# A change to a kernel

A Trainium2 kernel in Tile for eight cores. Each change is traced through the code before it is run; then its result is given, and at the end why.

## The inputs

From the reference program:

~~~python
D_MODEL = 1024
BATCH = 1
SEQ = 512
DEPTH = 2
GRID_W = 64
CTX_LEN = 256
HEAD_DIM = 64
NA_HEADS = 8
NA_WIDTH = NA_HEADS * HEAD_DIM
WIN_R = 8
WIN_C = 16
GQA_Q_HEADS = 8
GQA_KV_HEADS = 2
GQA_GROUP = GQA_Q_HEADS // GQA_KV_HEADS
GQA_WIDTH = GQA_Q_HEADS * HEAD_DIM
GQA_KV_WIDTH = GQA_KV_HEADS * HEAD_DIM
Q_BLOCK = 128
ROPE_THETA = 10000.0
ROT_AXIS = HEAD_DIM // 2
EPS = 1e-6
SPLIT_SIZES = (NA_WIDTH, NA_WIDTH, GQA_KV_WIDTH, GQA_KV_WIDTH,
               NA_WIDTH, GQA_WIDTH, NA_WIDTH, GQA_WIDTH, D_MODEL, D_MODEL)
KV_COLS = 2 * NA_WIDTH + 2 * GQA_KV_WIDTH
IN_COLS = sum(SPLIT_SIZES)
kernel_name = "hybrid_na_gqa_prefix_dit"
_drawn_inputs = setup_float32
def setup_float32(seed: int = 0) -> dict:
    key = jax.random.key(0)
    ks = jax.random.split(key, 16)
    f32 = jnp.float32
    nrm = lambda k, shape, s: jax.random.normal(k, shape, f32) * s
    return {
        "x": nrm(ks[0], (BATCH, SEQ, D_MODEL), 1.0),
        "c": nrm(ks[1], (BATCH, D_MODEL), 1.0),
        "ctx": nrm(ks[2], (BATCH, CTX_LEN, D_MODEL), 1.0),
        "c_ctx": nrm(ks[3], (D_MODEL,), 1.0),
        "w_ada": nrm(ks[4], (DEPTH, D_MODEL, 3 * D_MODEL), D_MODEL ** -0.5),
        "b_ada": nrm(ks[5], (DEPTH, 3 * D_MODEL), 0.02),
        "norm_g": 1.0 + nrm(ks[6], (DEPTH, D_MODEL), 0.05),
        "w_in": nrm(ks[7], (DEPTH, D_MODEL, IN_COLS), D_MODEL ** -0.5),
        "q_norm_a": 1.0 + nrm(ks[8], (DEPTH, HEAD_DIM), 0.05),
        "k_norm_a": 1.0 + nrm(ks[9], (DEPTH, HEAD_DIM), 0.05),
        "q_norm_b": 1.0 + nrm(ks[10], (DEPTH, HEAD_DIM), 0.05),
        "k_norm_b": 1.0 + nrm(ks[11], (DEPTH, HEAD_DIM), 0.05),
        "rpb": nrm(ks[12], (DEPTH, NA_HEADS, 2 * WIN_R - 1, 2 * WIN_C - 1), 0.1),
        "w_o_a": nrm(ks[13], (DEPTH, NA_WIDTH, D_MODEL), NA_WIDTH ** -0.5),
        "w_o_b": nrm(ks[14], (DEPTH, GQA_WIDTH, D_MODEL), GQA_WIDTH ** -0.5),
        "w_out": nrm(ks[15], (DEPTH, D_MODEL, D_MODEL), D_MODEL ** -0.5),
    }
def setup_float32(seed=0):
    import zlib
    import numpy as np
    out = dict(_drawn_inputs(seed))
    spreads = {}
    factors = {'b_ada': 3.645,
     'norm_g': 3.98,
     'q_norm_a': 8.0,
     'k_norm_a': 8.0,
     'q_norm_b': 8.0,
     'k_norm_b': 8.0,
     'rpb': 8.0}
    for name, (base, spread) in spreads.items():
        noise = np.random.default_rng([zlib.crc32(name.encode()), seed]).standard_normal(out[name].shape)
        drawn = base * np.exp(spread * noise) if base else spread * noise
        out[name] = __import__('jax').numpy.asarray(drawn.astype(out[name].dtype))
    for name, factor in factors.items():
        out[name] = (out[name] * factor).astype(out[name].dtype)
    return out
def setup_inputs():
    return {k: jnp.asarray(v).astype(jnp.bfloat16) for k, v in setup_float32(0).items()}
~~~

## The kernel

This version passes the check below. Lines that stand in the diff are not repeated here, as marked.

~~~python
import numpy as np
import ml_dtypes
import concourse.tile as tile
import concourse.bass as bass
from concourse import mybir
AF = mybir.ActivationFunctionType
OP = mybir.AluOpType
AX = mybir.AxisListType
BF, F32, F32R, F16 = mybir.dt.bfloat16, mybir.dt.float32, mybir.dt.float32r, mybir.dt.float16
ALL = ("core_a", "core_b", "hbm")
G = [list(range(8))]
SL = [(0, 3), (1, 5), (3, 7), (5, 8)]
XL = [(0, 4), (0, 6), (2, 8), (4, 8)]
XO = [0, 4, 10, 16]
NEG = -1e30
LO, HI, FULL = slice(0, 64), slice(64, 128), slice(0, 128)
def input_shard_spec():
    return {
        "ctx": (None, ALL, None),
        "w_ada": (None, None, ALL),
        "b_ada": (None, ALL),
        "rpb": (None, ALL, None, None),
    }
def _tables():
    cst = np.zeros((128, 512), np.float32)
    cst[:, 0:128] = np.eye(128)
    cst[:, 128:256] = 1.0 / 1024
    cst[0:64, 256:320] = 1.0 / 64
    cst[64:128, 320:384] = 1.0 / 64
    cst[0:64, 384:448] = np.eye(64)
    for h in range(2):
        for a in range(2):
            for j in range(16):
                cst[64 + a * 32 + h * 16 + j, 384 + 64 + h * 32 + a * 16 + j] = 1.0
    cst = cst.astype(ml_dtypes.bfloat16)
    tok = np.arange(512)
    col = (tok // 64) * 8 + tok % 8
    row = (tok % 64) // 8
    inv = 1.0 / (10000.0 ** (np.arange(16, dtype=np.float32) / 16))
    rope = np.zeros((64, 2, 512), np.float32)
    for a, pos in enumerate((row, col)):
        ang = pos[None, :].astype(np.float32) * inv[:, None].astype(np.float32)
        for h in range(2):
            s = slice(h * 32 + a * 16, h * 32 + a * 16 + 16)
            rope[s, 0] = np.cos(ang)
            rope[s, 1] = np.sin(ang) if h == 0 else -np.sin(ang)
    rope = rope.reshape(64, 2, 8, 2, 32).transpose(0, 1, 3, 2, 4).reshape(64, 2, 2, 256)
    p = np.arange(128)
    kc0 = (p // 64) * 8 + p % 8
    mask = np.full((128, 20, 8), NEG, np.float32)
    for kt in range(4):
        for s in range(*XL[kt]):
            qc = s * 8 + np.arange(8)
            cs = np.clip(qc - 8, 0, 48)
            kc = 16 * kt + kc0
            ok = (kc[:, None] >= cs[None]) & (kc[:, None] < cs[None] + 16)
            mask[:, XO[kt] + s - XL[kt][0], :] = np.where(ok, 0.0, NEG)
    return cst, np.ascontiguousarray(rope), mask.reshape(128, 160).astype(ml_dtypes.bfloat16)
def kernel(tc, ins, outs):
    nc = tc.nc
    v, sc, gp, pe = nc.vector, nc.scalar, nc.gpsimd, nc.tensor
    out = outs[0]
    x, c, ctx, c_ctx = ins["x"], ins["c"], ins["ctx"], ins["c_ctx"]
    w_ada, b_ada, norm_g, w_in = ins["w_ada"], ins["b_ada"], ins["norm_g"], ins["w_in"]
    pid = nc.partition_id()
    cst_np, rope_np, mask_np = _tables()
    cst_d = nc.inline_tensor(cst_np, name="cst_d")
    rope_d = nc.inline_tensor(rope_np, name="rope_d")
    mask_d = nc.inline_tensor(mask_np, name="mask_d")
    zero_d = nc.inline_tensor(np.zeros((2, 512), ml_dtypes.bfloat16), name="zero_d")
    rscr = nc.dram_tensor("rscr", (2, 512), BF, kind="Internal")
    escr = nc.dram_tensor("escr", (2, 16, 15, 32), BF, kind="Internal")
    with tc.sbuf_pool(name="sb", bufs=1) as sb, tc.psum_pool(name="psA", bufs=1) as psA, \
            tc.psum_pool(name="psB", bufs=4) as psB, tc.manual_schedule():
        sc.preload_act_table_set("natural_log_exp_and_others")
        def wide(tag):
            return psA.tile([128, 1024], F32, name=tag)
        def bank():
            return psB.tile([128, 512], F32, name="B")
        def T(shape, dt, name):
            return sb.tile(shape, dt, name=name)
        cv2 = T([128, 2, 8], BF, "cv2")
        wada = T([128, 2, 8, 384], BF, "wada")
        wsrc = w_ada.rearrange("l (p k) c -> l p k c", p=128)
        cst = T([128, 512], BF, "cst")
        rows = T([32, 128], BF, "rows")
        rows2 = T([4, 128], BF, "rows2")
        xn = T([64, 1024], BF, "xn")
        cn = T([32, 1024], BF, "cn")
# ... lines 90 to 107 stand in the diff
        WOUT = T([128, 8, 1024], BF, "WOUT")
        COLS = {"k": [(0, 1, 64), (1024, 4, 64)], "q": [(1280, 1, 64), (1792, 1, 64)],
                "v": [(512, 1, 64), (1152, 4, 64)], "z": [(2304, 1, 64), (2816, 1, 64)],
                "g": [(3328, 1, 128), (4352, 1, 128)]}
        def load_win(l, names):
            for nm in names:
                for i, (base, div, n) in enumerate(COLS[nm]):
                    off = (pid // div if div > 1 else pid) * n + base
                    nc.sync.dma_start(out=WC[nm][:, :, i * n:i * n + n],
                                      in_=w_in[l, :, bass.ds(off, n)].rearrange("(k p) c -> p k c", p=128))
        def conv(nm, e):
            if nm in "kq":
                e.tensor_copy(WF[nm][:, :, 0:64], WC[nm][:, :, 0:64])
                for h in range(2):
                    e.tensor_copy(WF[nm][:, :, 64 + 32 * h:96 + 32 * h].rearrange("p k (a j) -> p k a j", a=2),
                                  WC[nm][:, :, 64:128].rearrange("p k (a h j) -> p k h a j", a=2, h=2)[:, :, h])
            else:
                e.tensor_copy(WF[nm][:], WC[nm][:])
        def load_wo(l):
            for i in range(2):
                hs = slice(4 * i, 4 * i + 4)
                nc.sync.dma_start(out=WO[0:64, hs], in_=ins["w_o_a"][l].rearrange("(h p) c -> p h c", p=64)[:, hs])
                nc.sync.dma_start(out=WO[64:128, hs], in_=ins["w_o_b"][l].rearrange("(h p) c -> p h c", p=64)[:, hs])
            for i in range(4):
                hs = slice(2 * i, 2 * i + 2)
                nc.sync.dma_start(out=WOUT[:, hs], in_=ins["w_out"][l].rearrange("(k p) c -> p k c", p=128)[:, hs])
        load_win(0, "kq")
# ... lines 135 to 149 stand in the diff
        XT = T([128, 8, 96], F32, "XT")
        QA, KA, QB, KB = (T([128, 768], F32R, n) for n in ("QA", "KA", "QB", "KB"))
        VA = T([128, 6, 128], F16, "VA")
        VB = T([128, 6, 128], F16, "VB")
        BIAS = T([128, 20, 8, 8], BF, "BIAS")
        MOD = [T([128, 8, 6], F32, f"MOD{l}") for l in range(2)]
        HF = [T([128, 8 * n, 8], F32R, f"HF{n}") for n in (64, 32)]
        AT = [T([128, 8, 96], F16, f"AT{l}") for l in range(2)]
        TG = [T([128, 8, 2, 96], F16, f"TG{l}") for l in range(2)]
# ... lines 159 to 167 stand in the diff
        sqk = [T([128, 512], F32R, f"sqk{i}") for i in range(2)]
        rq = [T([128, 512], F32, f"rq{i}") for i in range(2)]
        nb = [T([128, 512], F32, f"nb{i}") for i in range(2)]
        pt = [T([128, 512], F16, f"pt{i}") for i in range(6)]
# ... lines 172 to 177 stand in the diff
        att = T([128, 768], F16, "att")
        tg = [T([128, 8, 2, n], F16, f"tg{n}") for n in (64, 32)]
        sg = [T([128, 512], F32, f"sg{i}") for i in range(2)]
        t1 = [t[:] for t in sg]
        m1 = [T([128, 4, 96], F16, f"m1{i}") for i in range(2)]
        m2 = [T([128, 4, 96], F16, f"m2{i}") for i in range(2)]
        mg = T([128, 8, 96], F16, "mg")
        xf = T([128, 8, 64], BF, "xf")
        xo = T([128, 512], BF, "xo")
        cs_ = T([128, 2, 8], F32, "cs_")
        ce = T([128, 2, 8], F32, "ce")
        chl = T([128, 4, 8], F16, "chl")
# ... lines 190 to 201 stand in the diff
        gp.memset(zt[:], 1.0)
        gp.tensor_copy(KA[64:65, :], zt[64:65, :])
        gp.tensor_copy(KB[0:1, :], zt[0:1, :])
        shared = [t[:] for t in MOD + HF + AT + TG + [OUT_]]
        with tc.collective(replica_groups=G, shared_outs=shared, sems=20) as cc:
            sems = iter(cc.sems)
            def bcast(dst, src, **kw):
                s = next(sems)
                inc = cc.remote_dma_broadcast_einops(dst, src, remote_sem=s, **kw)
                cc.wait_inc(s, inc, acquire=[dst])
            mods = {}
            def mod_part(l):
                mp = bank()[:, 0:12].rearrange("p (b q) -> p b q", b=3)
                for b in range(3):
                    for k in range(8):
                        pe.matmul(mp[:, b], lhsT=wada[:, l, k, b * 128:b * 128 + 128], rhs=chl[:, :, k],
                                  start=(k == 0), stop=(k == 7))
                mm = T([128, 3, 4], F32, f"mm{l}")
                my = T([128, 3, 2], F32, f"my{l}")
                v.tensor_copy(mm[:], mp)
                v.tensor_tensor(out=my[:], in0=mm[:, :, 0:2], in1=mm[:, :, 2:4], op=OP.add)
                v.tensor_tensor(out=my[:], in0=my[:], in1=vec[:, 16 + 3 * l:19 + 3 * l].unsqueeze(2).to_broadcast([128, 3, 2]), op=OP.add)
                bcast(MOD[l][:], my[:].rearrange("p a b -> p (a b)"), repeat="R p f -> S p R f")
            def mod_use(l):
                md = MOD[l][:].rearrange("p r (b q) -> p (r b) q", q=2)
                gs = T([128, 8, 2], F32, f"gs{l}")
                v.scalar_tensor_tensor(gs[:], md[:, 8:16], 1.0, vec[:, 8 * l:8 * l + 8].unsqueeze(2).to_broadcast([128, 8, 2]), op0=OP.add, op1=OP.mult)
# ... lines 229 to 236 stand in the diff
            pe.matmul(pr[:, 0:4], lhsT=rows2[:], rhs=ident[0:4, 0:4], start=True, stop=True)
            qb_ = T([128, 4], BF, "qb_")
            xps = wide("OA")[:].rearrange("p (b t) -> p b t", b=8)
            for b in range(8):
                pe.matmul(xps[:, b, 0:64], lhsT=xn[:, b * 128:b * 128 + 128], rhs=ident[0:64, 0:64], start=True, stop=True)
# ... lines 242 to 247 stand in the diff
            v.tensor_scalar(qkv[:, 0:2], pr2[:, 0:2], 0.125, None, op0=OP.mult)
            v.tensor_copy(qkv[:, 2:4], pr2[:, 2:4])
            def norm_h(l):
                ms = bank()
                for k in range(8):
                    pe.matmul(ms[:, 0:96], lhsT=on1024, rhs=sq[:, k], start=(k == 0), stop=(k == 7))
                sc.activation(rs[:], ms[:, 0:96], AF.Ln, bias=eps[:])
                sc.activation(rs[:], rs[:], AF.Exp, scale=-0.5)
                for s, n in ((slice(64, 96), 32), (slice(0, 64), 64)):
                    v.tensor_tensor(out=ht[:, :, s], in0=XT[:, :, s], in1=rs[:, s].unsqueeze(1).to_broadcast([128, 8, n]), op=OP.mult)
                if l == 0:
                    mod_use(0)
                sh, gs, gt = mods[l]
                for q, s in ((1, slice(64, 96)), (0, slice(0, 64))):
                    for b in range(8):
                        d = hf[q][:].rearrange("p t b -> p b t")[:, b]
                        if b in (2, 5, 7):
                            sc.activation(d, ht[:, b, s], AF.Identity, scale=gs[:, b, q:q + 1], bias=sh[:, b, q:q + 1])
                        else:
                            v.tensor_scalar(d, ht[:, b, s], gs[:, b, q:q + 1], sh[:, b, q:q + 1], op0=OP.mult, op1=OP.add)
                bcast(hv[1].rearrange("p R t b -> p R (t b)"), hf[1][:].rearrange("p t b -> p (t b)"), repeat="R p f -> S p R f")
                for i in range(2):
                    ts = slice(32 * i, 32 * i + 32)
                    bcast(hv[0][:, :, ts].rearrange("p R t b -> p R (t b)"), hf[0][:, ts].rearrange("p t b -> p (t b)"), repeat="R p f -> S p R f")
            def bias_tables(l):
                for kt in range(4):
                    s0, s1 = SL[kt]
                    o = XO[kt] + s0 - XL[kt][0]
                    n = s1 - s0
                    hi = 32 - (s0 - (2 * kt - 1)) * 8
# ... lines 278 to 298 stand in the diff
                rc = lambda k: HF[1][:, :, k]
                rx = lambda i: (lambda k: hv[0][:, :, 32 * i:32 * i + 32, k])
                rfull = lambda k: HF[0][:, :, k]
                xi = lambda t, i: t.rearrange("p (R t) -> p R t", R=8)
                def kq_bank(rhs, q):
                    ps = bank()
                    px(ps[:, 0:256], "k", rhs)
                    if q:
                        px(ps[:, 256:512], "q", rhs)
                    return ps
                def chain1(ps, n, i):
                    sc.activation(sqk[i % 2][:, 0:n], ps[:, 0:n], AF.Square)
                    ss = bank()
                    pe.matmul(ss[:, 0:n], lhsT=bd64, rhs=sqk[i % 2][:, 0:n], start=True, stop=True)
                    sc.activation(rq[i % 2][:, 0:n], ss[:, 0:n], AF.Ln, bias=eps[:])
                    sc.activation(rq[i % 2][:, 0:n], rq[i % 2][:, 0:n], AF.Exp, scale=-0.5)
                KQ = ((KA, KB, 2 + l, slice(0, 256)), (QA, QB, l, slice(256, 512)))
                def scale(dst, ps, r, cols, gi, part):
                    v.scalar_tensor_tensor(dst, ps[part, cols], qkv[part, gi:gi + 1], r[part, cols], op0=OP.mult, op1=OP.mult)
                def scale3(dst, ps, r, cols, gi, part):
                    v3 = lambda t: t.rearrange("p (R t) -> p R t", R=8)
# ... lines 320 to 333 stand in the diff
                    n2 = nb[i][:].rearrange("p (a t) -> p a t", a=2)
                    cos = lambda s: rope[s, 0, i].unsqueeze(1).to_broadcast([s.stop - s.start, 2, 256])
                    sin = lambda s: rope[s, 1, i].unsqueeze(1).to_broadcast([s.stop - s.start, 2, 256])
                    o2 = lambda t: t.rearrange("p (a t) -> p a t", a=2)
# ... lines 338 to 391 stand in the diff
                    q = QA[0:64, qt * 128:qt * 128 + 128]
                    pe.matmul(ps[:, 0:n], lhsT=q, rhs=KA[0:64, ks[0] * 64:ks[0] * 64 + n], start=True, stop=False)
                    for i, s in enumerate(ks):
                        kt, half = s // 2, s % 2
                        o = XO[kt] + 2 * qt - XL[kt][0]
                        pe.matmul(ps[:, i * 64:i * 64 + 64], lhsT=BIAS[:, o:o + 2].rearrange("p a b c -> p (a b c)"),
# ... lines 398 to 418 stand in the diff
                        ps = bank()
                        q = QB[64:128, t * 128:t * 128 + 128]
                        pe.matmul(ps[:], lhsT=q, rhs=KB[64:128, 0:512], start=True, stop=True)
# ... lines 422 to 429 stand in the diff
                        s0, s1 = SL[kt]
                        o = XO[kt] + s0 - XL[kt][0]
                        probs(i, QA, KA, kt, s0 * 64, s1 * 64, BIAS[:, o:o + s1 - s0].rearrange("p a b c -> p (a b c)"))
                    else:
                        probs(i, QA, KA, kt, 0, 512, None)
                def pva(i):
                    kt = KTS[i]
                    s0, s1 = SL[kt] if kt < 4 else (0, 8)
                    pe.matmul(oa[:, s0 * 64:s1 * 64], lhsT=VA[:, kt], rhs=pt[i][:, 0:(s1 - s0) * 64], start=(i == 0), stop=(i == 5))
                def pb(i):
# ... lines 440 to 466 stand in the diff
                        pe.matmul(mr[0:1, t * 128:t * 128 + 128], lhsT=mc[:, t:t + 1], rhs=ident, start=True, stop=True)
                    sc.activation(QA[64:65, 512:768], mr[0:1, 0:256], AF.Copy, scale=-1.0)
                    sc.activation(QB[0:1, 512:768], mr[0:1, 256:512], AF.Copy, scale=-1.0)
                    for i in range(2):
                        st = bank()
# ... lines 472 to 477 stand in the diff
                pb(0)
                pb(1)
                for i in range(6):
                    if i + 2 < 6:
                        pb(i + 2)
# ... lines 483 to 512 stand in the diff
                    for h in range(8):
                        for i, r in ((0, LO), (1, HI)):
                            pe.matmul(oo[i][:, b, 0:n], lhsT=WO[r, h, b * 128:b * 128 + 128], rhs=AT[l][r, h, 0:n], start=(h == 0), stop=(h == 7))
                    if b % 4 == 3:
                        i = b // 4
                        bs = slice(4 * i, 4 * i + 4)
                        v.tensor_tensor(out=m1[i][:, :, 0:n], in0=oo[0][:, bs, 0:n], in1=TG[l][:, bs, 0, 0:n], op=OP.mult)
# ... lines 520 to 534 stand in the diff
                        v.scalar_tensor_tensor(XT[:, b, s], ot[:, s], gt[:, b, q:q + 1], XT[:, b, s], op0=OP.mult, op1=OP.add)
                    if l == 0:
                        sc.activation(sq[:, b], XT[:, b], AF.Square)
                    else:
                        sc.activation(xf[:, b], XT[:, b, 0:64], AF.Copy)
                        if b % 4 == 3:
                            i = b // 4
                            fp = bank()
                            for j in range(4):
                                pe.matmul(fp[64 * i:64 * i + 64, j * 128:j * 128 + 128], lhsT=xf[:, 4 * i + j], rhs=ident, start=True, stop=True)
                            v.tensor_copy(xo[64 * i:64 * i + 64], fp[64 * i:64 * i + 64, :])
# ... lines 546 to 552 stand in the diff
        for i in range(2):
            ov = out[0, :, 512 * i:512 * i + 512].rearrange("(r s c) d -> r c s d", r=8, s=8)
            for r in range(8):
                (nc.sync if r % 2 else nc.scalar).dma_start(out=ov[r], in_=OUT[i][r * 8:r * 8 + 8])
~~~

## The check

Each version is built for the chip and then run in the instruction-level simulator with its race detector on. The run must end, and the outputs must be finite and agree with the reference within bounds. A version can fail by a data race, a semaphore race, a deadlock, NaN or inf, wrong values, a read of memory that it has not written, or a refusal by the build. The simulator fills memory that was never written with NaN and refuses most reads of bytes that still belong to an earlier tile. Tile gives a tile its slot at its first write; tiles of one tag take their slots in the order in which the code first writes them, while other ready work may be reordered; a deadlock over slots is found when the kernel is built.

## Change 1, to the kernel above

~~~diff
--- before.py
+++ after.py
@@ -90,18 +90,19 @@
         nc.sync.dma_start(out=cv2[:, 0, :], in_=c[0, :].rearrange("(p k) -> p k", p=128))
         nc.scalar.dma_start(out=cv2[:, 1, :], in_=c_ctx[:].rearrange("(p k) -> p k", p=128))
         nc.sync.dma_start(out=wada[:, 0, 0:4], in_=wsrc[0, :, 0:4])
-        nc.scalar.dma_start(out=cst[:], in_=cst_d[:, :])
         nc.sync.dma_start(out=wada[:, 0, 4:8], in_=wsrc[0, :, 4:8])
         v.memset(rows[:], 0.0)
         nc.scalar.dma_start(out=rows[16:22, :], in_=b_ada[:, :].flatten().rearrange("(r p) -> r p", p=128))
         nc.scalar.dma_start(out=rows[0:16, :], in_=norm_g[:, :].flatten().rearrange("(r p) -> r p", p=128))
-        nc.scalar.dma_start(out=cn[:], in_=ctx[0])
+        nc.scalar.dma_start(out=cst[:], in_=cst_d[:, :])
         nc.sync.dma_start(out=xn[:], in_=x[0].rearrange("(r c) d -> r c d", c=64)[:, bass.ds(pid * 8, 8), :])
-        for r0, nm in ((0, "q_norm_"), (2, "k_norm_")):
-            for i in range(2):
-                nc.scalar.dma_start(out=rows2[r0:r0 + 2, 64 * i:64 * i + 64], in_=ins[nm + "ab"[i]][:, :])
-        nc.scalar.dma_start(out=rscr[:, :], in_=zero_d[:, :])
-        nc.scalar.dma_start(out=rscr[:, 8:473], in_=ins["rpb"][:, 0].rearrange("l a b -> l (a b)"))
+        def late_loads():
+            nc.scalar.dma_start(out=cn[:], in_=ctx[0])
+            nc.scalar.dma_start(out=rscr[:, :], in_=zero_d[:, :])
+            nc.scalar.dma_start(out=rscr[:, 8:473], in_=ins["rpb"][:, 0].rearrange("l a b -> l (a b)"))
+            for r0, nm in ((0, "q_norm_"), (2, "k_norm_")):
+                for i in range(2):
+                    nc.scalar.dma_start(out=rows2[r0:r0 + 2, 64 * i:64 * i + 64], in_=ins[nm + "ab"[i]][:, :])
         WC = {n: T([128, 8, w], BF, "WC" + n) for n, w in (("k", 128), ("q", 128), ("v", 128), ("z", 128), ("g", 256))}
         WF = {n: T([128, 8, w], F32R, "WF" + n) for n, w in (("k", 128), ("q", 128), ("v", 128), ("z", 128), ("g", 256))}
         WO = T([128, 8, 1024], BF, "WO")
@@ -135,15 +136,11 @@
         rope = T([128, 2, 2, 256], F32, "rope")
         mask = T([128, 20, 8], BF, "mask")
         TB = [T([128, 8, 32], BF, f"TB{l}") for l in range(2)]
-        nc.sync.dma_start(out=rope[64:128], in_=rope_d[:, :, :, :])
-        nc.sync.dma_start(out=mask[:], in_=mask_d[:, :].rearrange("p (s c) -> p s c", c=8))
-        for l in range(2):
-            nc.scalar.dma_start(out=escr[l], in_=bass.AP(rscr, l * 512, [[1, 16], [31, 15], [1, 32]]))
         def load_tb(l):
             for g2 in range(2):
                 nc.sync.dma_start(out=TB[l][g2 * 64:g2 * 64 + 64].rearrange("p a b -> p (a b)"),
                                   in_=bass.AP(escr, (l * 16 + g2 * 8) * 480, [[32, 8], [480, 8], [1, 256]]))
-        cf = T([128, 256], F32R, "cf")
+        cf = T([128, 128], F32R, "cf")
         eps = T([128, 1], F32, "eps")
         vec = T([128, 32], F32, "vec")
         qkv = T([128, 4], F32, "qkv")
@@ -159,9 +156,9 @@
         OUT_ = T([128, 8, 512], BF, "OUT")
         OUT = [OUT_[64 * i:64 * i + 64] for i in range(2)]
         hv = [HF[q][:].rearrange("p (R t) b -> p R t b", R=8) for q in range(2)]
-        ident, on1024, bd64 = cst[:, 0:128], cf[:, 0:128], cf[:, 128:256]
+        ident, on1024, bd64 = cst[:, 0:128], cst[:, 128:256], cf[:]
         zt = T([128, 768], F32, "zt")
-        sq = T([128, 8, 96], F32R, "sq")
+        sq = T([128, 8, 96], BF, "sq")
         rs = T([128, 96], F32, "rs")
         ht = T([128, 8, 96], F32, "ht")
         hf = [T([128, n, 8], F32R, f"hf{n}") for n in (64, 32)]
@@ -172,6 +169,7 @@
         mm_ = T([128, 4], F32, "mm_")
         ma, mb, mc = (T([128, 4], BF, n) for n in ("ma", "mb", "mc"))
         mbc = T([128, 4], BF, "mbc")
+        vt = T([128, 768], F16, "vt")
         sz = T([128, 768], F32, "sz")
         lnd = T([128, 768], F32, "lnd")
         t2 = [lnd[:, 0:512], zt[:, 0:512]]
@@ -190,12 +188,13 @@
         v.memset(eps[:], 1e-6)
         v.tensor_scalar(cs_[:], cv2[:], -1.0, 80.0, op0=OP.mult, op1=OP.min)
         sc.activation(ce[:], cs_[:], AF.Exp)
+        late_loads()
         v.tensor_scalar(ce[:], ce[:], 1.0, None, op0=OP.add)
         v.reciprocal(ce[:], ce[:])
         v.tensor_tensor(out=cs_[:], in0=cv2[:], in1=ce[:], op=OP.mult)
         v.tensor_copy(chl[:, 0:2], cs_[:])
         v.tensor_tensor(out=chl[:, 2:4], in0=cs_[:], in1=chl[:, 0:2], op=OP.subtract)
-        v.tensor_copy(cf[:], cst[:, 128:384])
+        v.tensor_copy(cf[:], cst[:, 256:384])
         gp.memset(zt[:], 0.0)
         for t, s in ((QA, HI), (QB, LO), (KA, HI), (KB, LO)):
             gp.tensor_copy(t[s, :], zt[s, :])
@@ -229,8 +228,11 @@
                 mods[l] = (md[:, 0:8], gs, md[:, 16:24])
             vps = bank()
             pe.matmul(vps[:, 0:32], lhsT=rows[:], rhs=ident[0:32, 0:32], start=True, stop=True)
-            sc.activation(vec[:], vps[:, 0:32], AF.Copy)
+            v.tensor_copy(vec[:], vps[:, 0:32])
             mod_part(0)
+            nc.sync.dma_start(out=rope[64:128], in_=rope_d[:, :, :, :])
+            nc.sync.dma_start(out=mask[:], in_=mask_d[:, :].rearrange("p (s c) -> p s c", c=8))
+            load_win(0, "vz")
             conv("k", gp)
             conv("q", gp)
             pr = bank()
@@ -242,6 +244,8 @@
                 pe.matmul(xps[:, b, 64:96], lhsT=cn[:, b * 128:b * 128 + 128], rhs=ident[0:32, 0:32], start=True, stop=True)
             v.tensor_copy(XT[:], xps[:, :, 0:96])
             sc.activation(sq[:], XT[:], AF.Square)
+            for l in range(2):
+                nc.scalar.dma_start(out=escr[l], in_=bass.AP(rscr, l * 512, [[1, 16], [31, 15], [1, 32]]))
             v.tensor_copy(qb_[:], pr[:, 0:4])
             pr2 = bank()
             pe.matmul(pr2[:, 0:4], lhsT=cst[:, 384:512], rhs=qb_[:], start=True, stop=True)
@@ -278,21 +282,23 @@
                     src = TB[l][:, ::-1, hi - 8 * n:hi][:, :, ::-1].rearrange("p r (s c) -> p s r c", c=8)
                     gp.tensor_tensor(out=BIAS[:, o:o + n], in0=src,
                                      in1=mask[:, o:o + n].unsqueeze(2).to_broadcast([128, n, 8, 8]), op=OP.add)
-            gp.memset(BIAS[:], NEG)
-            gp.memset(VA[:], 1.0)
-            gp.memset(VB[:], 1.0)
-            load_tb(0)
+            conv("v", gp)
             for l in range(2):
                 cq = l == 0
                 xc = lambda t: t[:, 0:512].rearrange("p (R t) -> p R t", R=8)
                 if l == 0:
                     norm_h(0)
-                    sc.activation(WC["v"][0:1, 0, 0:1], HF[1][0:1, 0, 0:1].bitcast(F32), AF.Copy)
-                    load_win(0, "vzg")
+                    gp.memset(BIAS[:], NEG)
+                    conv("z", gp)
+                    load_tb(0)
+                    sc.activation(WC["g"][0:1, 0, 0:1], HF[1][0:1, 0, 0:1].bitcast(F32), AF.Copy)
+                    load_win(0, "g")
                     nc.sync.dma_start(out=wada[:, 1], in_=wsrc[1])
                     load_wo(0)
                     load_tb(1)
-                bias_tables(l)
+                    bias_tables(0)
+                    gp.memset(VA[:], 1.0)
+                    gp.memset(VB[:], 1.0)
                 def px(dst, nm, rhs, off=0):
                     for k in range(8):
                         pe.matmul(dst, lhsT=WF[nm][:, k, off:off + 128], rhs=rhs(k), start=(k == 0), stop=(k == 7))
@@ -320,14 +326,6 @@
                     v.scalar_tensor_tensor(dst, v3(ps[part, cols]), qkv[part, gi:gi + 1], v3(r[part, cols]), op0=OP.mult, op1=OP.mult)
                 def chunk(t, i, part):
                     return t[part, 0:512].rearrange("p (R h t) -> p R h t", R=8, h=2)[:, :, i, :]
-                pc = kq_bank(rc, cq)
-                px0 = kq_bank(rx(0), True)
-                chain1(pc, 512 if cq else 256, 0)
-                for TA, TB_, gi, cols in KQ[:2 if cq else 1]:
-                    scale(TA[LO, 512:768], pc, rq[0], cols, gi, LO)
-                    scale(TB_[HI, 512:768], pc, rq[0], cols, gi, HI)
-                px1 = kq_bank(rx(1), True)
-                chain1(px0, 512, 1)
                 def rope_b(i, ps, r):
                     for j, (TA, TB_, gi, cols) in enumerate(KQ):
                         scale(nb[i][HI, cols], ps, r, cols, gi, HI)
@@ -338,54 +336,52 @@
                     a, b = slice(64, 96), slice(96, 128)
                     gp.tensor_tensor(out=o2(t2[i])[a], in0=n2[b], in1=sin(b), op=OP.mult)
                     v.tensor_tensor(out=o2(t2[i])[b], in0=n2[a], in1=sin(a), op=OP.mult)
-                    v.tensor_tensor(out=o2(t1[i])[HI], in0=n2[HI], in1=cos(HI), op=OP.mult)
+                    (v if i else gp).tensor_tensor(out=o2(t1[i])[HI], in0=n2[HI], in1=cos(HI), op=OP.mult)
                 def rope_add(i):
                     for TA, TB_, gi, cols in KQ:
                         v3 = lambda t: t[HI, cols].rearrange("p (R t) -> p R t", R=8)
-                        v.tensor_tensor(out=chunk(TB_, i, HI), in0=v3(t1[i]), in1=v3(t2[i]), op=OP.add)
+                        (v if i else gp).tensor_tensor(out=chunk(TB_, i, HI), in0=v3(t1[i]), in1=v3(t2[i]), op=OP.add)
+                def pieces(nm, out_, rhs, off, ks):
+                    for k in ks:
+                        pe.matmul(out_, lhsT=WF[nm][:, k, off:off + 128], rhs=rhs(k), start=(k == 0), stop=(k == 7))
+                def sig_a(ps, e):
+                    v.tensor_scalar(e, ps, -1.0, 35.0, op0=OP.mult, op1=OP.min)
+                def sig_b(e):
+                    sc.activation(e, e, AF.Exp)
+                    sc.activation(e, e, AF.Ln, bias=1.0)
+                def sig_c(dst, e):
+                    sc.activation(dst, e, AF.Exp, scale=-1.0)
+                pc = kq_bank(rc, cq)
+                vt_ = wide("OA")[:, 0:768]
+                px(vt_[:, 512:768], "v", rc)
+                chain1(pc, 512 if cq else 256, 0)
+                for TA, TB_, gi, cols in KQ[:2 if cq else 1]:
+                    scale(TA[LO, 512:768], pc, rq[0], cols, gi, LO)
+                    scale(TB_[HI, 512:768], pc, rq[0], cols, gi, HI)
+                px0 = kq_bank(rx(0), True)
+                chain1(px0, 512, 1)
+                px1 = kq_bank(rx(1), True)
                 rope_b(0, px0, rq[1])
                 for TA, TB_, gi, cols in KQ:
                     scale3(chunk(TA, 0, LO), px0, rq[1], cols, gi, LO)
                 rope_add(0)
-                if l == 0:
-                    conv("v", gp)
+                pieces("v", vt_[:, 0:512], rfull, 0, range(0, 4))
                 chain1(px1, 512, 0)
+                pieces("v", vt_[:, 0:512], rfull, 0, range(4, 8))
                 for TA, TB_, gi, cols in KQ:
                     scale3(chunk(TA, 1, LO), px1, rq[0], cols, gi, LO)
                 rope_b(1, px1, rq[0])
-                rope_add(1)
-                vp = wide("OA")[:, 0:768].rearrange("p (t c) -> p t c", t=6)
-                for t in (4, 5, 0, 1, 2, 3):
-                    for k in range(8):
-                        lt = HF[0][:, t * 128:t * 128 + 128, k] if t < 4 else HF[1][:, (t - 4) * 128:(t - 3) * 128, k]
-                        pe.matmul(vp[:, t], lhsT=lt, rhs=WF["v"][:, k, :], start=(k == 0), stop=(k == 7))
-                sc.activation(VA[:, :, 0:64], vp[:, :, 0:64], AF.Copy)
-                sc.activation(VB[:, :, 64:128], vp[:, :, 64:128], AF.Copy)
-                def sigmoid_of(ps, n, dst, i, view=None):
-                    e = sg[i % 2]
-                    v.tensor_scalar(e[:, 0:n], ps[:, 0:n], -1.0, 35.0, op0=OP.mult, op1=OP.min)
-                    sc.activation(e[:, 0:n], e[:, 0:n], AF.Exp)
-                    sc.activation(e[:, 0:n], e[:, 0:n], AF.Ln, bias=1.0)
-                    src = e[:, 0:n]
-                    sc.activation(dst, src.rearrange("p (s f) -> p s f", s=8) if view else src, AF.Exp, scale=-1.0)
-                if l == 0:
-                    conv("z", gp)
+                sc.activation(vt[:], vt_, AF.Copy)
                 zx = bank()
                 px(zx[:], "z", rfull)
-                sigmoid_of(zx, 512, sz[:, 0:512], 0)
-                v.tensor_tensor(out=sz[:, 0:512], in0=sz[:, 0:512], in1=zx[:], op=OP.mult)
-                if cq:
-                    zc = bank()
-                    px(zc[:, 0:256], "z", rc)
-                    sigmoid_of(zc, 256, sz[:, 512:768], 1)
-                    v.tensor_tensor(out=sz[:, 512:768], in0=sz[:, 512:768], in1=zc[:, 0:256], op=OP.mult)
-                def mrow(TQ, srow, cols, cm):
+                rope_add(1)
+                def mrow(TQ, srow, cols, cm, mr=None):
                     mr = bank()
                     n = len(cm)
                     for t, m in enumerate(cm):
                         pe.matmul(mr[0:1, t * 128:t * 128 + 128], lhsT=m, rhs=ident, start=True, stop=True)
                     sc.activation(TQ[srow:srow + 1, cols], mr[0:1, 0:n * 128], AF.Copy, scale=-1.0)
-                for qt in range(4):
+                def max_a(qt):
                     ps = bank()
                     ks = range(max(0, 2 * qt - 1), min(8, 2 * qt + 3))
                     n = len(ks) * 64
@@ -398,21 +394,31 @@
                                   rhs=ident[:, half * 64:half * 64 + 64], start=False, stop=(i == len(ks) - 1))
                     pe.matmul(ps[:, n:n + 256], lhsT=q, rhs=KA[0:64, 512:768], start=True, stop=True)
                     v.reduce_max(ma[:, qt:qt + 1], ps[:, 0:n + 256], axis=AX.X)
+                sig_a(zx[:], sg[0][:])
+                max_a(0)
+                max_a(1)
+                sig_b(sg[0][:])
+                sig_c(sz[:, 0:512], sg[0][:])
+                vp = wide("OB")[:, 0:768].rearrange("p (t c) -> p t c", t=6)
+                for t in range(6):
+                    pe.matmul(vp[:, t], lhsT=vt[:, t * 128:t * 128 + 128], rhs=ident, start=True, stop=True)
+                max_a(2)
+                v.tensor_tensor(out=sz[:, 0:512], in0=sz[:, 0:512], in1=zx[:], op=OP.mult)
+                max_a(3)
+                sc.activation(VA[:, :, 0:64], vp[:, :, 0:64], AF.Copy)
+                sc.activation(VB[:, :, 64:128], vp[:, :, 64:128], AF.Copy)
                 if cq:
+                    zc = bank()
+                    px(zc[:, 0:256], "z", rc)
                     for i, (TQ, TK, part) in enumerate(((QA, KA, LO), (QB, KB, HI))):
                         ps = bank()
                         for t in range(2):
                             pe.matmul(ps[:, 256 * t:256 * t + 256], lhsT=TQ[part, 512 + t * 128:640 + t * 128], rhs=TK[part, 512:768], start=True, stop=True)
                         v.reduce_max(mc[:, 2 * i:2 * i + 2], ps[:].rearrange("p (t k) -> p t k", t=2), axis=AX.X)
-                mrow(QA, 64, slice(0, 512), [ma[:, t:t + 1] for t in range(4)])
-                def probs(i, TQ, TK, kt, q0, q1, bias):
-                    st = bank()
-                    n = q1 - q0
-                    if bias is not None:
-                        pe.matmul(st[:, 0:n], lhsT=ident, rhs=bias, start=True, stop=False)
-                    pe.matmul(st[:, 0:n], lhsT=TK[:, kt * 128:kt * 128 + 128], rhs=TQ[:, q0:q1], start=(bias is None), stop=True)
-                    sc.activation(pt[i][:, 0:n], st[:, 0:n], AF.Exp)
-                KTS = (4, 5, 0, 1, 2, 3)
+                    sig_a(zc[:, 0:256], sg[1][:, 0:256])
+                    sig_b(sg[1][:, 0:256])
+                    sig_c(sz[:, 512:768], sg[1][:, 0:256])
+                    v.tensor_tensor(out=sz[:, 512:768], in0=sz[:, 512:768], in1=zc[:, 0:256], op=OP.mult)
                 def max_b(j):
                     pc_ = bank()
                     for t in (2 * j, 2 * j + 1):
@@ -422,8 +428,14 @@
                         pe.matmul(pc_[:, 256 * (t % 2):256 * (t % 2) + 256], lhsT=q, rhs=KB[64:128, 512:768], start=True, stop=True)
                         v.reduce_max(mb[:, t:t + 1], ps[:], axis=AX.X)
                     v.reduce_max(mbc[:, 2 * j:2 * j + 2], pc_[:].rearrange("p (t k) -> p t k", t=2), axis=AX.X)
-                oa = wide("OA")[:, 0:768]
-                ob = wide("OB")[:, 0:768]
+                def probs(i, TQ, TK, kt, q0, q1, bias):
+                    st = bank()
+                    n = q1 - q0
+                    if bias is not None:
+                        pe.matmul(st[:, 0:n], lhsT=ident, rhs=bias, start=True, stop=False)
+                    pe.matmul(st[:, 0:n], lhsT=TK[:, kt * 128:kt * 128 + 128], rhs=TQ[:, q0:q1], start=(bias is None), stop=True)
+                    sc.activation(pt[i][:, 0:n], st[:, 0:n], AF.Exp)
+                KTS = (4, 5, 0, 1, 2, 3)
                 def pa(i):
                     kt = KTS[i]
                     if kt < 4:
@@ -440,27 +452,51 @@
                     probs(i, QB, KB, KTS[i], 0, 512, None)
                 def pvb(i):
                     pe.matmul(ob[:, 0:512], lhsT=VB[:, KTS[i]], rhs=pt[i][:], start=(i == 0), stop=(i == 5))
-                def post(o_, num, den, cols):
+                def post_a(o_, num, den, cols):
                     sc.activation(lnd[num, cols], o_[den, cols], AF.Ln)
                     sc.activation(lnd[num, cols], lnd[num, cols], AF.Exp, scale=-1.0)
+                def post_b(o_, num, den, cols):
                     v.tensor_tensor(out=lnd[num, cols], in0=lnd[num, cols], in1=sz[num, cols], op=OP.mult)
                     v.tensor_tensor(out=att[num, cols], in0=lnd[num, cols], in1=o_[num, cols], op=OP.mult)
+                def post(*a):
+                    post_a(*a)
+                    post_b(*a)
+                if l == 0:
+                    conv("g", gp)
                 max_b(0)
+                ga = wide("OB")
+                px(ga[:, 0:512], "g", rfull, 0)
+                mrow(QA, 64, slice(0, 512), [ma[:, t:t + 1] for t in range(4)])
+                oa = wide("OA")[:, 0:768]
+                sig_a(ga[:, 0:512], sg[0][:])
+                max_b(1)
                 pa(0)
                 pa(1)
-                max_b(1)
+                sig_b(sg[0][:])
+                sig_c(tg[0][:, :, 0, :], sg[0][:].rearrange("p (s f) -> p s f", s=8))
+                v.tensor_tensor(out=mb[:], in0=mb[:], in1=mbc[:], op=OP.max)
+                if cq:
+                    for j in range(2):
+                        px(ga[:, 512 + 256 * j:768 + 256 * j], "g", rc, 128 * j)
+                    sig_a(ga[:, 512:1024], sg[1][:])
                 pva(0)
                 pa(2)
                 pva(1)
                 pa(3)
                 pva(2)
-                v.tensor_tensor(out=mb[:], in0=mb[:], in1=mbc[:], op=OP.max)
+                mrow(QB, 0, slice(0, 512), [mb[:, t:t + 1] for t in range(4)])
                 pa(4)
                 pva(3)
                 pa(5)
                 pva(4)
-                mrow(QB, 0, slice(0, 512), [mb[:, t:t + 1] for t in range(4)])
+                if cq:
+                    sig_b(sg[1][:])
+                    sig_c(tg[1][:].rearrange("p s j f -> p j s f"), sg[1][:].rearrange("p (j s f) -> p j s f", j=2, s=8))
+                gb = bank()
+                px(gb[:], "g", rfull, 128)
+                sig_a(gb[:], sg[0][:])
                 pva(5)
+                ob = wide("OB")[:, 0:768]
                 if cq:
                     mr = bank()
                     for t in range(4):
@@ -472,6 +508,11 @@
                         for j, (TQ, TK) in enumerate(((QA, KA), (QB, KB))):
                             pe.matmul(st[:, 256 * j:256 * j + 256], lhsT=TK[:, 512 + i * 128:640 + i * 128], rhs=TQ[:, 512:768], start=True, stop=True)
                         sc.activation(pt[i][:], st[:], AF.Exp)
+                sig_b(sg[0][:])
+                sig_c(tg[0][:, :, 1, :], sg[0][:].rearrange("p (s f) -> p s f", s=8))
+                bcast(TG[l][:, :, :, 0:64], tg[0][:], rearrange="R p S j f -> S p R j f")
+                if cq:
+                    bcast(TG[l][:, :, :, 64:96], tg[1][:], rearrange="R p S j f -> S p R j f")
                     for j, (V_, o_) in enumerate(((VA, oa), (VB, ob))):
                         for i in range(2):
                             pe.matmul(o_[:, 512:768], lhsT=V_[:, 4 + i], rhs=pt[i][:, 256 * j:256 * j + 256], start=(i == 0), stop=(i == 1))
@@ -483,30 +524,14 @@
                     pvb(i)
                     if i == 1:
                         post(oa, LO, HI, slice(0, 768 if cq else 512))
-                if cq:
-                    post(ob, HI, LO, slice(512, 768))
-                    bcast(AT[l][:, :, 64:96], att[:, 512:768].rearrange("p (s f) -> p s f", s=8), rearrange="R p S f -> S p R f")
+                        if l == 0:
+                            mod_part(1)
+                            mod_use(1)
+                    if i == 3 and cq:
+                        post(ob, HI, LO, slice(512, 768))
+                        bcast(AT[l][:, :, 64:96], att[:, 512:768].rearrange("p (s f) -> p s f", s=8), rearrange="R p S f -> S p R f")
                 post(ob, HI, LO, slice(0, 512))
                 bcast(AT[l][:, :, 0:64], att[:, 0:512].rearrange("p (s f) -> p s f", s=8), rearrange="R p S f -> S p R f")
-                if l == 0:
-                    conv("g", gp)
-                n_ = 0
-                for j in range(2):
-                    g_ = bank()
-                    px(g_[:], "g", rfull, 128 * j)
-                    sigmoid_of(g_, 512, tg[0][:, :, j, :], j, True)
-                if cq:
-                    g_ = bank()
-                    for j in range(2):
-                        px(g_[:, 256 * j:256 * j + 256], "g", rc, 128 * j)
-                    e = sg[0]
-                    v.tensor_scalar(e[:], g_[:], -1.0, 35.0, op0=OP.mult, op1=OP.min)
-                    sc.activation(e[:], e[:], AF.Exp)
-                    sc.activation(e[:], e[:], AF.Ln, bias=1.0)
-                    sc.activation(tg[1][:].rearrange("p s j f -> p j s f"), e[:].rearrange("p (j s f) -> p j s f", j=2, s=8), AF.Exp, scale=-1.0)
-                bcast(TG[l][:, :, :, 0:64], tg[0][:], rearrange="R p S j f -> S p R j f")
-                if cq:
-                    bcast(TG[l][:, :, :, 64:96], tg[1][:], rearrange="R p S j f -> S p R j f")
                 n = 96 if cq else 64
                 oo = [wide(t)[:].rearrange("p (b t) -> p b t", b=8) for t in ("OA", "OB")]
                 for b in range(8):
@@ -520,15 +545,15 @@
                         v.tensor_tensor(out=m2[i][:, :, 0:n], in0=oo[1][:, bs, 0:n], in1=TG[l][:, bs, 1, 0:n], op=OP.mult)
                         v.tensor_tensor(out=mg[:, bs, 0:n], in0=m1[i][:, :, 0:n], in1=m2[i][:, :, 0:n], op=OP.add)
                 if l == 0:
-                    sc.activation(WC["k"][0:1, 0, 0:1], AT[0][0:1, 0, 0:1], AF.Copy)
+                    gp.tensor_copy(WC["k"][0:1, 0, 0:1], AT[0][0:1, 0, 0:1])
                     load_win(1, "kqvzg")
-                    mod_part(1)
+                    bias_tables(1)
+                    for nm in "kqv":
+                        conv(nm, gp)
                 gt = mods[l][2]
-                if l == 0:
-                    mod_use(1)
-                ots = [bank()[:].rearrange("p (b t) -> p b t", b=4) for _ in range(2)]
+                ots = [bank()[:].rearrange("p (b t) -> p b t", b=4) for _ in range(4)]
                 for b in range(8):
-                    ot = ots[b // 4][:, b % 4, 0:n]
+                    ot = ots[b % 4][:, b // 4, 0:n]
                     for k in range(8):
                         pe.matmul(ot, lhsT=WOUT[:, k, b * 128:b * 128 + 128], rhs=mg[:, k, 0:n], start=(k == 0), stop=(k == 7))
                     for q, s in ((0, slice(0, 64)), (1, slice(64, 96)))[:2 if cq else 1]:
@@ -546,7 +571,7 @@
                             bcast(OUT[i], xo[64 * i:64 * i + 64], repeat="R p f -> S p R f")
                 if l == 0:
                     norm_h(1)
-                    for nm in "kqvzg":
+                    for nm in "zg":
                         conv(nm, gp)
                     sc.activation(WO[0:1, 0, 0:1], HF[0][0:1, 511, 0:1].bitcast(F32), AF.Copy)
                     load_wo(1)
~~~

### Trace

1. Hunks in order.
   - Hunk 1 moves the loads of `cst`, `cn`, `rscr` and `rows2`, some into `late_loads`.
   - Hunk 2 removes the early loads of `rope`, `mask` and `escr`, and halves `cf`.
   - Hunk 3 makes `on1024` a bf16 slice of `cst`, and makes `sq` bf16.
   - Hunk 4 adds `vt`, f16 [128, 768].
   - Hunk 5 calls `late_loads` and narrows the `cf` copy.
   - Hunk 6 moves the `vec` copy to the vector engine and loads `rope`, `mask` and `v`/`z` weights.
   - Hunk 7 places the `escr` copies after the `sq` activation.
   - Hunk 8 reorders the memsets, `conv`, `load_tb` and `bias_tables`.
   - Hunks 9 to 11 move bank use, put part of the rotary work on gpsimd, and compute v as `vt_` (tag OA) then transpose it through `vp` (tag OB).
   - Hunks 12 to 14 reorder the maxima, the sigmoids and `ga` (OB), `gb` (B).
   - Hunks 15 and 16 move the broadcasts and `mod_part(1)`.
   - Hunk 17 converts layer 1 weights earlier and changes `ots` from two banks to four.
   - Hunk 18 leaves "zg" to convert after `norm_h(1)`.

2. Space. Per partition `cf` falls from 1024 to 512 bytes, `sq` from 3072 to 1536, and `vt` adds 1536. The net is 512 bytes less, so no sum is needed.

3. Are the late loads written before their first reads? `late_loads()` is traced right after `sc.activation(ce[:], cs_[:], AF.Exp)`. The first read of `rows2` is `pe.matmul(pr[:, 0:4], lhsT=rows2[:], ...)`, and of `cn` the `xps` matmuls, both later. `rscr` is written there and read by the `escr` copies after the `sq` activation; `load_tb(0)` reads `escr` later still. `rope` and `mask` are loaded after `mod_part(0)`, ahead of `bias_tables(0)` and `rope_b`. Every name has its writer in front of its reader.

4. Are operands legal? `pe.matmul(ms[:, 0:96], lhsT=on1024, rhs=sq[:, k], ...)` now has bf16 on both sides. The bd64 matmul keeps float32r on both sides, since `bd64` is `cf[:]` and `sqk` is F32R; `cf` copies columns 256:384, which hold the 1/64 blocks. The transpose pairs f16 `vt` with bf16 `ident`, two 16-bit types. The gpsimd operations in `rope_b(0)` and `rope_add(0)` touch `nb`, `rope`, `sg`, `lnd`, `QB`, `KB`, all SBUF, so the Trainium skill's ban on gpsimd in PSUM is not met.

5. Does the new v path give the same values? `px(vt_[:, 512:768], "v", rc)` gives channel rows by context tokens; the two `pieces` calls run k 0..3 and 4..7 with start at k=0 and stop at k=7 into columns 0:512, a separate 2 KiB bank from 512:768. Between them `chain1(px1, ...)` writes another bank. Then `vp[:, t]` is `vt` block t transposed: tokens by channels. Six blocks of 128 columns put t=0..3 in the first bank and 4, 5 in the second. This matches the old `vp`.

6. Wide tags, one slot each. OA: `xps`, `vt_` (last read `sc.activation(vt[:], vt_, AF.Copy)`), `oa` (first write `pva(0)`), then `oo[0]`. OB: `vp` (last reads the VA and VB copies), `ga` (last read `sig_a(ga[:, 512:1024], ...)`), `ob`, first written after `pva(5)`, then `oo[1]`. Each earlier tile's last access is issued before the next first write, so nothing closes on itself there.

7. Tag B, four slots, first part of the layer. `pc`, ss, `px0`, ss fill four; `px1` is fifth and needs one of them freed, and `pc`'s last reads are the `scale` lines ahead of `px0`. `zx`, then `max_a(0)`, `max_a(1)`, `max_a(2)` fill four; `max_a(3)` needs one of them freed, and even `zx`'s last read, `v.tensor_tensor(out=sz[:, 0:512], ..., in1=zx[:], ...)`, stands just before it. `zc` with two `ps` makes three. `max_b` holds `pc_` and two `ps`: three. Probabilities, `mr`, `gb` and `mod_part(1)`'s `mp` are each read soon after being written. These all drain.

8. Collective counts. Broadcasts: MOD 2, HF 3 per layer for 6, TG 3, AT 3, OUT 2: 16 against `sems=20`. Taken in the same order on each core.

9. Layer 0 weights. `conv` of k, q, v for layer 1 overwrites `WF` after the last layer 0 `px` reads. `gp.memset(BIAS[:], NEG)` runs once, and `bias_tables(1)` comes after layer 0's last BIAS reads in `pa` and `max_a`. TB[1] was requested by `load_tb(1)` in layer 0. Closed.

10. Tag B, the output projection: `ots = [... for _ in range(4)]`, `ot = ots[b % 4][:, b // 4, 0:n]`. First writes at b=0, 1, 2, 3 take four different slots. Each tile is used again: b=4 writes and reads `ots[0]`, b=5 `ots[1]`, b=6 `ots[2]`, b=7 `ots[3]`. So between b=3 and b=4 all four slots are held. For l=0 the loop allocates nothing else; after b=7 `norm_h(1)` takes `ms`, and by then `ots[0]` is finished.

11. Does l=1 ask for a fifth slot inside the loop? Yes: the unchanged branch runs `if b % 4 == 3:` then `fp = bank()` and `pe.matmul(fp[64 * i:64 * i + 64, ...], lhsT=xf[:, 4 * i + j], rhs=ident, ...)`. At b=3, i=0, that first write needs a B slot. The earliest to be freed, `ots[0]`, is last read by the `v.scalar_tensor_tensor` of b=4, which waits on eight b=4 matmuls. Those matmuls are issued on the tensor engine after the `fp` matmuls.

12. Could the b=4 matmuls pass the `fp` matmuls? The kernel is inside `tc.manual_schedule()`, so the written order is the tensor engine's order; the Trainium skill's TensorE page states that matmuls start and complete in program order. `fp` waits for `ots[0]` to be freed, that waits for b=4's matmuls, and those stand behind `fp`. In the old form `ots[b // 4]` held two slots, and at b=3 `ots[0]` was finished too, so `fp` had room. Freer scheduling would let b=4 run ahead, and that is the one escape; the `with` line speaks against it.

13. Weighing. Values, operands and other slot uses close in steps 3 to 9. The cycle in step 11 occurs at l=1, b=3 on every core and does not depend on timing. A slot cycle of this sort is found as the kernel is built, so it would precede any simulated fault. The forecast is a deadlock over the four B banks.

Verdict before the run: it deadlocks (chance of passing: 7 in 100).

### Result

The version deadlocked.

~~~text
concourse.bass_interp.DeadlockException: Deadlock detected!
Tile B_1514 (needed by I-1515, InstMatmult from kernel.py::569) is waiting for a slot of tag 'B' (without tag= or offset=, a tile's tag is its name) of pool 'psB' (bufs=4); all of that tag's slots are held by B_1470, B_1471, B_1472, B_1473.
If the tiles on a line above must be live at the same time, raise bufs= for their tag or give some of them another tag.
Core 0, ins I-1516, InstMatmult from kernel.py::569 deadlocked waiting for instruction I-1515, InstMatmult from kernel.py::569 to start in instruction I-1516
Core 0, ins I-1517, InstMatmult from kernel.py::569 deadlocked waiting for instruction I-1516, InstMatmult from kernel.py::569 to start in instruction I-1517
Core 0, ins I-1519, InstTensorCopy from kernel.py::570 deadlocked waiting for instruction I-1516, InstMatmult from kernel.py::569 to complete in instruction I-1519
Core 0, ins I-1519, InstTensorCopy from kernel.py::570 deadlocked waiting for instruction I-1518, InstMatmult from kernel.py::569 to complete in instruction I-1519
Core 0, ins I-1519, InstTensorCopy from kernel.py::570 deadlocked waiting for instruction I-1517, InstMatmult 
~~~

## Trying a fix

Step 11 found it. B_1470 to B_1473 are the four `ots` banks; B_1514 is `fp` at b=3 in layer 1, whose matmul I-1515 (line 569) gets no slot. `fp` needs space outside psB; OA and OB serve, their `oo` reads preceding this loop.

~~~diff
--- before.py
+++ after.py
@@ -565,5 +565,5 @@
                         if b % 4 == 3:
                             i = b // 4
-                            fp = bank()
+                            fp = wide(("OA", "OB")[i])
                             for j in range(4):
                                 pe.matmul(fp[64 * i:64 * i + 64, j * 128:j * 128 + 128], lhsT=xf[:, 4 * i + j], rhs=ident, start=True, stop=True)
~~~

`fp` at b=3 takes OA and at b=7 takes OB. Both `oo` tiles are last read by the products that build `mg`, ahead of every output projection matmul, so neither first write can wait on a later one. The four-bank `ots` stays and PSUM does not grow, since both tags exist. Each 512-column output fits one bank. The remaining risk is a numerical or cross-core fault elsewhere in this large change that the build failure hid. Chance of passing: 85 in 100.

The patched version was refused by the build.

~~~text
           AssertionError: tensor_copy free size mismatch: AP[0] has 512 elements per partition, AP[1] has 1024 elements per partition
~~~

### A second try, on top of the first

The patch of the first try fell short; its cause is not contradicted, since the build now stops on a shape instead of on the slot cycle. `bank()` gave `fp` 512 columns, whereas `wide` gives a tile of [128, 1024]. The four matmuls name columns `j * 128:j * 128 + 128` for j from 0 to 3 and so still fill 0:512. The unchanged line `v.tensor_copy(xo[64 * i:64 * i + 64], fp[64 * i:64 * i + 64, :])` takes every column of `fp`: AP[0] is `xo` with 512 elements per partition, AP[1] is `fp` with 1024. The repair is to make `fp` a 512-column view. Cutting it where it is taken, as `oa` and `ob` are cut to 0:768, keeps the matmuls and the copy as they stand and leaves the unwritten upper half unread.

~~~diff
--- before.py
+++ after.py
@@ -565,5 +565,5 @@
                         if b % 4 == 3:
                             i = b // 4
-                            fp = wide(("OA", "OB")[i])
+                            fp = wide(("OA", "OB")[i])[:, 0:512]
                             for j in range(4):
                                 pe.matmul(fp[64 * i:64 * i + 64, j * 128:j * 128 + 128], lhsT=xf[:, 4 * i + j], rhs=ident, start=True, stop=True)
~~~

With the view cut to 0:512, both sides of the copy have 512 elements per partition, and only columns written by the four matmuls are read. The slots stay as in the first try: OA at b=3, OB at b=7, both free once `mg` is built, so the cycle over B should stay away. The size error may have stood in front of a later scheduling, race or value fault from the rest of the change, which is the risk left. Chance of passing: 86 in 100.

The patched version passed the check.

The pass confirms that `fp` was the fifth claimant and that its 512-column view fits; it tests no hunk alone, and the patched version was not run on a chip. The patch cures the fault and gives up no part of the change. "`fp` needs space outside psB" is false: taking `ots` as two tiles with `ots[b // 4]` in layer 1 would also leave a slot in psB, at the price of the four-bank spread there.

## Why change 1 failed

Tile gives a tile its slot at its first write, and under `tc.manual_schedule()` the tensor engine keeps the written order. So a first write must not wait for a slot that is freed only by matmuls written behind it. Before the change only `ots[0]` had been written at b=3; `ots[1]` got its slot at b=4, so `fp` had room.

On a chip. The build stops while the instructions are being ordered, so no program exists and nothing reaches a chip.

The trace in hindsight. Steps 10 and 11 decided it, and so did the order argument of step 12. The counts in steps 2, 7 and 8 recount correctly. The failing run stopped in the build and so showed nothing of the values in steps 3, 5 and 9; the patched version keeps those lines and passes. Two details in steps 1 and 12 are false, and neither bears on the verdict. Step 1 counts 18 hunks where the diff has 17: the `ots` change and the earlier layer 1 `conv` calls stand in hunk 16, the "zg" line in hunk 17. Step 12 says that the old `ots[b // 4]` "held two slots, and at b=3 `ots[0]` was finished too"; a slot is given at the first write, and the old `ots[1]` was first written at b=4, so only one was held.

To carry over. When a change spreads accumulators over more tiles of one tag and revisits them in rotation, count, at the first write of each inner tile and on every layer's branch, the tiles already written whose last use is written later, against `bufs`, taking the engine's written order as fixed under manual scheduling.
